# Low-part query tiles of the stick-breaking attention scores: one zero-padded full-height tile per head, with a larger query buffer pool

A Trainium2 kernel in Tile, reviewed for correctness before it was run.

## The reference

~~~python
import jax, jax.numpy as jnp
from jax import lax
import numpy as np
D_MODEL = 1024
BATCH = 1
SEQ = 1024
DEPTH = 2
MIX_WIDTH = D_MODEL
LRU_WIDTH = MIX_WIDTH // 2
LRU_HEADS = 8
LRU_HEAD_DIM = LRU_WIDTH // LRU_HEADS
LRU_CONV_WIDTH = 4
LRU_C = 8.0
SB_HEADS = 8
SB_HEAD_DIM = (MIX_WIDTH - LRU_WIDTH) // SB_HEADS
SB_WIDTH = SB_HEADS * SB_HEAD_DIM
Q_BLOCK = 128
IN_PROJ_WIDTH = 2 * LRU_WIDTH + 3 * SB_WIDTH
CONF_WIDTH = D_MODEL
CONF_CONV_WIDTH = 31
D_FF = 4 * D_MODEL
RMS_EPS = 1e-6
LN_EPS = 1e-5
N_EVEN = (DEPTH + 1) // 2
N_ODD = DEPTH // 2
kernel_name = "hybrid_rglru_stickbreak_conformer_trunk"
def rms_norm(x, g):
    xf = x.astype(jnp.float32)
    y = xf * lax.rsqrt(jnp.mean(xf * xf, axis=-1, keepdims=True) + RMS_EPS)
    return (y * g.astype(jnp.float32)).astype(x.dtype)
def layer_norm(x, g, b):
    xf = x.astype(jnp.float32)
    mu = jnp.mean(xf, axis=-1, keepdims=True)
    xc = xf - mu
    var = jnp.mean(xc * xc, axis=-1, keepdims=True)
    y = xc * lax.rsqrt(var + LN_EPS) * g.astype(jnp.float32) + b.astype(jnp.float32)
    return y.astype(x.dtype)
def causal_depthwise_conv(x, w, b):
    K, C = w.shape
    y = lax.conv_general_dilated(
        x, w[:, None, :].astype(x.dtype), window_strides=(1,), padding=[(K - 1, 0)],
        dimension_numbers=('NWC', 'WIO', 'NWC'), feature_group_count=C)
    return y + b
def rg_lru(x, gate_a_w, gate_a_b, gate_x_w, gate_x_b, lam):
    B, S, _ = x.shape
    xh = x.reshape(B, S, LRU_HEADS, LRU_HEAD_DIM)
    r = jax.nn.sigmoid(jnp.einsum('bshi,hij->bshj', xh, gate_a_w).reshape(B, S, LRU_WIDTH) + gate_a_b).astype(jnp.float32)
    i = jax.nn.sigmoid(jnp.einsum('bshi,hij->bshj', xh, gate_x_w).reshape(B, S, LRU_WIDTH) + gate_x_b).astype(jnp.float32)
    log_a = LRU_C * r * jax.nn.log_sigmoid(lam.astype(jnp.float32))
    a = jnp.exp(log_a)
    inp = jnp.sqrt(jnp.maximum(-jnp.expm1(2.0 * log_a), 0.0)) * (i * x.astype(jnp.float32))
    def combine(left, right):
        a_l, b_l = left
        a_r, b_r = right
        return a_l * a_r, a_r * b_l + b_r
    _, h = lax.associative_scan(combine, (a, inp), axis=1)
    return h.astype(x.dtype)
def stick_breaking_attention(q, k, v):
    B, S, H, Dh = q.shape
    scale = Dh ** -0.5
    out_blocks = []
    for blk in range(S // Q_BLOCK):
        q0 = blk * Q_BLOCK
        q1 = q0 + Q_BLOCK
        z = jnp.einsum('bthd,bshd->bhts', q[:, q0:q1].astype(jnp.float32),
                       k[:, :q1].astype(jnp.float32)) * scale
        t_pos = jnp.arange(q0, q1)[:, None]
        s_pos = jnp.arange(q1)[None, :]
        causal = s_pos < t_pos
        log_keep = jnp.where(causal, jax.nn.log_sigmoid(-z), 0.0)
        log_remain = lax.cumsum(log_keep, axis=3, reverse=True) - log_keep
        w = jnp.where(causal, jnp.exp(jax.nn.log_sigmoid(z) + log_remain), 0.0)
        out_blocks.append(jnp.einsum('bhts,bshd->bthd', w, v[:, :q1].astype(jnp.float32)))
    return jnp.concatenate(out_blocks, axis=1).astype(q.dtype)
def lru_sb_mixer(h, w_in, conv_w, conv_b, ga_w, ga_b, gx_w, gx_b, lam, w_out):
    B, S, _ = h.shape
    proj = h @ w_in
    gate, x_rec, q, k, v = jnp.split(
        proj, [LRU_WIDTH, 2 * LRU_WIDTH, 2 * LRU_WIDTH + SB_WIDTH, 2 * LRU_WIDTH + 2 * SB_WIDTH], axis=-1)
    x_rec = causal_depthwise_conv(x_rec, conv_w, conv_b)
    y_lru = jax.nn.gelu(gate) * rg_lru(x_rec, ga_w, ga_b, gx_w, gx_b, lam)
    y_sb = stick_breaking_attention(
        q.reshape(B, S, SB_HEADS, SB_HEAD_DIM),
        k.reshape(B, S, SB_HEADS, SB_HEAD_DIM),
        v.reshape(B, S, SB_HEADS, SB_HEAD_DIM)).reshape(B, S, SB_WIDTH)
    return jnp.concatenate([y_lru, y_sb], axis=-1) @ w_out
def conformer_conv_module(h, pw1_w, pw1_b, dw_w, dw_b, ln_g, ln_b, pw2_w, pw2_b):
    u = h @ pw1_w + pw1_b
    u = u[..., :CONF_WIDTH] * jax.nn.sigmoid(u[..., CONF_WIDTH:])
    u = causal_depthwise_conv(u, dw_w, dw_b)
    u = jax.nn.silu(layer_norm(u, ln_g, ln_b))
    return u @ pw2_w + pw2_b
def sq_relu_mlp(h, w1, w2):
    a = jax.nn.relu(h @ w1)
    return (a * a) @ w2
def setup_inputs(seed: int = 0) -> dict:
    key = jax.random.key(seed)
    ks = iter(jax.random.split(key, 40))
    f32 = jnp.float32
    def nrm(shape, fan_in):
        return jax.random.normal(next(ks), shape, f32) * (fan_in ** -0.5)
    def gain(shape):
        return 1.0 + 0.02 * jax.random.normal(next(ks), shape, f32)
    def bias(shape):
        return 0.02 * jax.random.normal(next(ks), shape, f32)
    x = jax.random.normal(next(ks), (BATCH, SEQ, D_MODEL), f32)
    ev_norm_g = gain((N_EVEN, D_MODEL))
    ev_w_in = nrm((N_EVEN, D_MODEL, IN_PROJ_WIDTH), D_MODEL)
    ev_conv_w = nrm((N_EVEN, LRU_CONV_WIDTH, LRU_WIDTH), LRU_CONV_WIDTH)
    ev_conv_b = bias((N_EVEN, LRU_WIDTH))
    ev_gate_a_w = nrm((N_EVEN, LRU_HEADS, LRU_HEAD_DIM, LRU_HEAD_DIM), LRU_HEAD_DIM)
    ev_gate_a_b = bias((N_EVEN, LRU_WIDTH))
    ev_gate_x_w = nrm((N_EVEN, LRU_HEADS, LRU_HEAD_DIM, LRU_HEAD_DIM), LRU_HEAD_DIM)
    ev_gate_x_b = bias((N_EVEN, LRU_WIDTH))
    u = jax.random.uniform(next(ks), (N_EVEN, LRU_WIDTH), f32, 0.9, 0.999)
    a0 = u ** (1.0 / LRU_C)
    ev_lam = jnp.log(a0) - jnp.log1p(-a0)
    ev_w_out = nrm((N_EVEN, MIX_WIDTH, D_MODEL), MIX_WIDTH)
    od_norm_g = gain((N_ODD, D_MODEL))
    od_pw1_w = nrm((N_ODD, D_MODEL, 2 * CONF_WIDTH), D_MODEL)
    od_pw1_b = bias((N_ODD, 2 * CONF_WIDTH))
    od_dw_w = nrm((N_ODD, CONF_CONV_WIDTH, CONF_WIDTH), CONF_CONV_WIDTH)
    od_dw_b = bias((N_ODD, CONF_WIDTH))
    od_ln_g = gain((N_ODD, CONF_WIDTH))
    od_ln_b = bias((N_ODD, CONF_WIDTH))
    od_pw2_w = nrm((N_ODD, CONF_WIDTH, D_MODEL), CONF_WIDTH)
    od_pw2_b = bias((N_ODD, D_MODEL))
    mlp_norm_g = gain((DEPTH, D_MODEL))
    mlp_w1 = nrm((DEPTH, D_MODEL, D_FF), D_MODEL)
    mlp_w2 = nrm((DEPTH, D_FF, D_MODEL), D_FF)
    final_g = gain((D_MODEL,))
    return {
        "x": x,
        "ev_norm_g": ev_norm_g, "ev_w_in": ev_w_in, "ev_conv_w": ev_conv_w, "ev_conv_b": ev_conv_b,
        "ev_gate_a_w": ev_gate_a_w, "ev_gate_a_b": ev_gate_a_b, "ev_gate_x_w": ev_gate_x_w,
        "ev_gate_x_b": ev_gate_x_b, "ev_lam": ev_lam, "ev_w_out": ev_w_out,
        "od_norm_g": od_norm_g, "od_pw1_w": od_pw1_w, "od_pw1_b": od_pw1_b, "od_dw_w": od_dw_w,
        "od_dw_b": od_dw_b, "od_ln_g": od_ln_g, "od_ln_b": od_ln_b, "od_pw2_w": od_pw2_w,
        "od_pw2_b": od_pw2_b,
        "mlp_norm_g": mlp_norm_g, "mlp_w1": mlp_w1, "mlp_w2": mlp_w2, "final_g": final_g,
    }
def reference(x, ev_norm_g, ev_w_in, ev_conv_w, ev_conv_b, ev_gate_a_w, ev_gate_a_b,
              ev_gate_x_w, ev_gate_x_b, ev_lam, ev_w_out,
              od_norm_g, od_pw1_w, od_pw1_b, od_dw_w, od_dw_b, od_ln_g, od_ln_b,
              od_pw2_w, od_pw2_b, mlp_norm_g, mlp_w1, mlp_w2, final_g):
    for layer in range(DEPTH):
        j = layer // 2
        if layer % 2 == 0:
            h = rms_norm(x, ev_norm_g[j])
            x = x + lru_sb_mixer(h, ev_w_in[j], ev_conv_w[j], ev_conv_b[j], ev_gate_a_w[j],
                                 ev_gate_a_b[j], ev_gate_x_w[j], ev_gate_x_b[j], ev_lam[j],
                                 ev_w_out[j])
        else:
            h = rms_norm(x, od_norm_g[j])
            x = x + conformer_conv_module(h, od_pw1_w[j], od_pw1_b[j], od_dw_w[j], od_dw_b[j],
                                          od_ln_g[j], od_ln_b[j], od_pw2_w[j], od_pw2_b[j])
        h = rms_norm(x, mlp_norm_g[layer])
        x = x + sq_relu_mlp(h, mlp_w1[layer], mlp_w2[layer])
    return rms_norm(x, final_g)
_drawn_inputs = setup_inputs
def setup_inputs(seed=0):
    import zlib
    import numpy as np
    out = dict(_drawn_inputs(seed))
    spreads = {}
    factors = {'ev_norm_g': 3.846,
     'ev_gate_a_b': 8.0,
     'ev_gate_x_b': 8.0,
     'od_norm_g': 107.708,
     'od_pw1_b': 105.272,
     'od_dw_b': 148.272,
     'od_ln_g': 200.0,
     'od_ln_b': 200.0,
     'od_pw2_b': 184.928,
     'final_g': 24.361,
     'mlp_norm_g': 8.0}
    for name, (base, spread) in spreads.items():
        noise = np.random.default_rng([zlib.crc32(name.encode()), seed]).standard_normal(out[name].shape)
        drawn = base * np.exp(spread * noise) if base else spread * noise
        out[name] = __import__('jax').numpy.asarray(drawn.astype(out[name].dtype))
    for name, factor in factors.items():
        out[name] = (out[name] * factor).astype(out[name].dtype)
    return out
~~~

## The kernel before

This version passed the check below.

~~~python
from contextlib import ExitStack, nullcontext
import concourse.bass as bass
import concourse.tile as tile
from concourse import mybir
from concourse.masks import make_identity
from concourse._compat import with_exitstack
F32 = mybir.dt.float32
F32R = mybir.dt.float32r
BF16 = mybir.dt.bfloat16
AF = mybir.ActivationFunctionType
ALU = mybir.AluOpType
PSUM = bass.MemoryType.PSUM
P = 128
D = 1024
S = 1024
C = 512
NCH = S // C
KT = D // P
NH = 2
TT = C // P
FF = 4096
KCONV = 31
HALO = KCONV - 1
G = 4
RMS_EPS = 1e-6
LN_EPS = 1e-5
@with_exitstack
def tile_hybrid_trunk(
    ctx: ExitStack,
    tc: tile.TileContext,
    x_in, ev_norm_g, ev_w_in, ev_conv_w, ev_conv_b, ev_gate_a_w, ev_gate_a_b,
    ev_gate_x_w, ev_gate_x_b, ev_lam, ev_w_out, od_norm_g, od_pw1_w, od_pw1_b,
    od_dw_w, od_dw_b, od_ln_g, od_ln_b, od_pw2_w, od_pw2_b, mlp_norm_g, mlp_w1,
    mlp_w2, final_g, out,
):
    nc = tc.nc
    V, A, T, Q = nc.vector, nc.scalar, nc.tensor, nc.gpsimd
    cp = ctx.enter_context(tc.tile_pool(name="cp", bufs=1))
    hp_ = ctx.enter_context(tc.tile_pool(name="hp", bufs=48))
    wp = ctx.enter_context(tc.tile_pool(name="wp", bufs=4))
    lp = ctx.enter_context(tc.tile_pool(name="lp", bufs=8))
    sp = ctx.enter_context(tc.tile_pool(name="sp", bufs=12))
    ps = ctx.enter_context(tc.tile_pool(name="ps", bufs=2, space=PSUM))
    def ht(name, dt=F32R):
        return hp_.tile([P, C], dt, tag="h", name=name)
    def hf(name):
        return ht(name, F32)
    def xt_(name, dt=F32):
        return ht(name, dt)
    def lt(name):
        return lp.tile([P, HALO + C], F32, tag="l", name=name)
    def mm_ps(name):
        return mmp[0].tile([P, C], F32, tag="mm", bufs=mmp[1], name=name)
    def m1_ps(name):
        return mmp[0].tile([P, C], F32, tag="m1", bufs=2, name=name)
    def tr_ps(name):
        return ps.tile([P, C], F32, tag="tr", bufs=2, name=name)
    ident = cp.tile([P, P], F32, name="ident")
    make_identity(nc, ident)
    ident_b = cp.tile([P, P], BF16, name="ident_b")
    make_identity(nc, ident_b)
    mask = cp.tile([P, P], BF16, name="mask")
    Q.memset(mask, 0.0)
    Q.affine_select(out=mask, in_=mask, pattern=[[-1, P]], compare_op=ALU.is_gt,
                    fill=-1e30, base=0, channel_multiplier=1)
    mhalf = cp.tile([P, 1], F32, name="mhalf")
    Q.memset(mhalf, -0.5)
    waiting, credit = [], [0.0]
    def paced(ins, n):
        credit[0] = credit[0] + n if waiting else 0.0
        while waiting and credit[0] >= 1:
            with tc.issue_after(ins.ins):
                waiting.pop(0)()
            credit[0] -= 1
    def raw_tile(name):
        return wp.tile([P, 2048], F32, tag="raw", bufs=2, name=name)
    def split_w(raw, name):
        hi = wp.tile([P, 1024], F32R, tag="wh", bufs=4, name=f"wh_{name}")
        lo = wp.tile([P, 1024], F32R, tag="wl", bufs=4, name=f"wl_{name}")
        A.copy(hi, raw)
        paced(V.tensor_tensor(lo, raw, hi.bitcast(F32), op=ALU.subtract), 1)
        return hi, lo
    def col_units(w, c0, c1, name):
        raw = raw_tile(f"raw_{name}")
        wk = w.rearrange("(k p) m -> p k m", p=P)
        if c1 == c0 + P:
            r3 = raw.rearrange("p (k m) -> p k m", k=KT)
            nc.sync.dma_start(r3, wk[:, :, c0:c0 + 2 * P])
            srcs = [r3[:, :, i * P:(i + 1) * P] for i in range(2)]
        else:
            r4 = raw.rearrange("p (i k m) -> p i k m", i=2, k=KT)
            srcs = [r4[:, i] for i in range(2)]
            for r, c in zip(srcs, (c0, c1)):
                nc.sync.dma_start(r, wk[:, :, c:c + P])
        def unit(i):
            hi = wp.tile([P, KT, P], F32R, tag="wh", bufs=4, name=f"wh_{name}{i}")
            lo = wp.tile([P, KT, P], F32R, tag="wl", bufs=4, name=f"wl_{name}{i}")
            A.copy(hi, srcs[i])
            paced(V.tensor_tensor(lo, srcs[i], hi.bitcast(F32), op=ALU.subtract), 2)
            return hi, lo
        return unit
    def row_load(w, k0, c0, name):
        raw = raw_tile(f"raw_{name}")
        ks = [k0 + i for i in range(4)] if isinstance(k0, int) else list(k0)
        i = 0
        while i < 4:
            n = 1
            while i + n < 4 and ks[i + n] == ks[i] + n:
                n += 1
            nc.sync.dma_start(raw[:, i * C:(i + n) * C].rearrange("p (k m) -> p k m", k=n),
                              w[ks[i] * P:(ks[i] + n) * P, c0:c0 + C].rearrange("(k p) m -> p k m", p=P))
            i += n
        return raw
    def row_unit(raw, i, name):
        hi, lo = split_w(raw[:, i * 1024:(i + 1) * 1024], f"{name}{i}")
        return [(hi[:, j * C:(j + 1) * C], lo[:, j * C:(j + 1) * C]) for j in range(2)]
    def row_units(w, k0, c0, name):
        raw = row_load(w, k0, c0, name)
        return row_unit(raw, 0, name) + row_unit(raw, 1, name)
    def mm3(acc, prs):
        n = len(prs)
        for i, ((lh, ll), (rh, rl)) in enumerate(prs):
            T.matmul(acc, ll, rh, start=(i == 0), stop=False)
            T.matmul(acc, lh, rl, start=False, stop=False)
            T.matmul(acc, lh, rh, start=False, stop=(i == n - 1))
    def colmm(acc, unit, hT):
        hi, lo = unit
        mm3(acc, [((hi[:, k, :], lo[:, k, :]), hT[k]) for k in range(KT)])
    def split(src, name):
        hi, lo = ht(f"{name}h"), ht(f"{name}l")
        A.copy(hi, src)
        V.tensor_tensor(lo, src, hi.bitcast(F32), op=ALU.subtract)
        return hi, lo
    def rstd_of(xt, junk, name, vector=False):
        rs = sp.tile([P, 1], F32, tag="rs", name=f"rs_{name}")
        if vector:
            st = sp.tile([P, NH, 6], F32, tag="st", name=f"nst_{name}")
            for h in range(NH):
                V.bn_stats(st[:, h, :], xt[h])
            mv = sp.tile([P, 2], F32, tag="mv", name=f"nmv_{name}")
            V.bn_aggr(mv, st)
            V.scalar_tensor_tensor(rs, mv[:, 0:1], mv[:, 0:1], mv[:, 1:2], op0=ALU.mult, op1=ALU.add)
            Q.tensor_scalar(rs, rs, RMS_EPS, None, op0=ALU.add)
        else:
            ss = sp.tile([P, 2], F32, tag="ss", name=f"ss_{name}")
            for h in range(NH):
                A.activation(junk, xt[h], AF.Square, accum_out=ss[:, h:h + 1])
            Q.tensor_tensor(rs, ss[:, 0:1], ss[:, 1:2], op=ALU.add)
            Q.tensor_scalar(rs, rs, 1.0 / D, RMS_EPS, op0=ALU.mult, op1=ALU.add)
        Q.tensor_tensor(rs, rs, mhalf, op=ALU.pow)
        return rs
    def norm(xt, g, g0, temp, name):
        res = []
        for _ in norm_parts(xt, g, g0, temp, name, TT, res):
            pass
        return res
    def norm_parts(xt, g, g0, temp, name, nt, res):
        rs = []
        for t0 in range(0, TT, nt):
            ts = slice(t0 * P, (t0 + nt) * P)
            for h in range(NH):
                xn = [temp(f"xn_{name}{h}{t}")[:, :C] for t in range(t0, t0 + nt)]
                for t in range(t0, t0 + nt):
                    if h == 0:
                        rs.append(rstd_of(xt[t], xn[t - t0], f"{name}{t}", name == "e0" and t % 2 == 1))
                    V.tensor_scalar(xn[t - t0], xt[t][h], rs[t], None, op0=ALU.mult)
                for kk in range(KT // NH):
                    k = h * (KT // NH) + kk
                    pt = tr_ps(f"nps_{name}{k}")[:, :nt * P]
                    for i in range(nt):
                        T.transpose(pt[:, i * P:(i + 1) * P], xn[i][:, kk * P:(kk + 1) * P], ident)
                    if t0 == 0:
                        res.append((ht(f"hh_{name}{k}"), ht(f"hl_{name}{k}")))
                    hi, lo = res[k]
                    gk = vec(g, g0 + k)
                    ins = A.activation(hi[:, ts], pt, AF.Identity, scale=gk)
                    ins2 = V.scalar_tensor_tensor(lo[:, ts], pt, gk, hi[:, ts].bitcast(F32), op0=ALU.mult,
                                                  op1=ALU.subtract)
                    yield ins, ins2
    def load_x(c, temp, name, ts=range(TT)):
        xt = []
        for t in ts:
            r = (c * TT + t) * P
            hs = [temp(f"{name}{c}{t}{h}") for h in range(NH)]
            for h in range(NH):
                nc.sync.dma_start(hs[h], x_in[0, r:r + P, h * C:(h + 1) * C])
            xt.append(hs)
        return xt
    def rows_into_x(acts, ws, h, xt, name):
        for t in range(TT):
            acc = mm_ps(f"o_{name}{t}")
            mm3(acc, [((a[0][:, t * P:(t + 1) * P], a[1][:, t * P:(t + 1) * P]), w)
                      for a, w in zip(acts, ws)])
            paced(V.tensor_tensor(xt[t][h], acc, xt[t][h], op=ALU.add), 1.5)
    def mlp(layer, hT, xt, name):
        acts, units = {}, {}
        def m1(f):
            if f % 2 == 0:
                units[f] = units[f + 1] = col_units(mlp_w1[layer], f * P, (f + 1) * P, f"w1{name}{f}")
            acc = m1_ps(f"m1_{name}{f}")
            colmm(acc, units[f](f % 2), hT)
            r = bt(f"r_{name}{f}")
            A.activation(r, acc, AF.Relu)
            hi, lo = bt(f"ah_{name}{f}", F32R), bt(f"al_{name}{f}", F32R)
            A.activation(hi, r, AF.Square)
            A.activation(r, r, AF.Square)
            paced(V.tensor_tensor(lo, r, hi.bitcast(F32), op=ALU.subtract), 2.5)
            acts[f] = (hi, lo)
        def m2(g, h):
            ws = row_units(mlp_w2[layer], g * G, h * C, f"w2{name}{g}{h}")
            rows_into_x([acts[g * G + i] for i in range(G)], ws, h, xt, f"{name}{g}{h}")
        NF = FF // P
        order = [(m1, f) for f in range(G)]
        for g in range(NG):
            n = (g + 1) * G
            order += [(m1, n)] if n < NF else []
            order += [(m2, g, 0), (m2, g, 1)]
            order += [(m1, f) for f in range(n + 1, min(n + G, NF))]
        return [(i, lambda s=s: s[0](*s[1:])) for i, s in enumerate(order)]
    NG = FF // (G * P)
    w_in = ev_w_in[0]
    y = [[None] * KT for _ in range(NCH)]
    dp = ctx.enter_context(tc.tile_pool(name="dp", bufs=1, space=bass.MemoryType.DRAM))
    with tc.tile_pool(name="p1", bufs=1) as p1, tc.tile_pool(name="ps1", bufs=1, space=PSUM) as ps1:
        mmp = (ps1, 2)
        def qt(name):
            return p1.tile([P, C], F32R, tag="q", bufs=7, name=name)
        def rt(name):
            return p1.tile([P, C], F32, tag="r", bufs=3, name=name)
        def at(name):
            return p1.tile([P, C + 8], F32, tag="a", bufs=6, name=name)
        def yt(name):
            return p1.tile([P, C], F32, tag="y", bufs=2, name=name)
        vecs = {}
        def load_vecs(groups, dma, name):
            rows = [(nm, ap.rearrange("a (k p) -> (a k) p", p=P)) for nm, ap in groups]
            nrow = sum(r.shape[0] for _, r in rows)
            t = cp.tile([P, nrow], F32, name=f"vec{name}")
            raw, off = lt(f"vraw{name}"), 0
            for nm, ap in rows:
                n = ap.shape[0]
                dma(raw[off:off + n, :P], ap)
                vecs[nm] = (t, off)
                off += n
            pt = tr_ps(f"vecps{name}")
            T.transpose(pt[:, :nrow], raw[:nrow, :P], ident[:nrow, :nrow])
            V.tensor_copy(t, pt[:, :nrow])
        def vec(nm, i):
            t, off = vecs[nm]
            return t[:, off + i:off + i + 1]
        NB = 2
        xa = load_x(0, xt_, "xa", range(NB))
        load_vecs([("ev_g", ev_norm_g)], nc.scalar.dma_start, "e")
        wraw = [row_load(w_in, 0, 2048, "v0")]
        xa += load_x(0, xt_, "xa", range(NB, TT))
        wraw.append(row_load(w_in, 4, 2048, "v1"))
        xa2 = load_x(1, xt_, "xa")
        vt, wv, hT = [], [], [[]]
        def v_cols(c, ts=range(TT)):
            for t in ts:
                acc = mm_ps(f"v{c}{t}")
                mm3(acc, [((hT[c][k][0][:, t * P:(t + 1) * P], hT[c][k][1][:, t * P:(t + 1) * P]), wv[k])
                          for k in range(KT)])
                v_ = xt_(f"vt{c}{t}")
                A.copy(v_, acc)
                vt.append(v_)
        for i, (ins, ins2) in enumerate(norm_parts(xa, "ev_g", 0, at, "e0", NB, hT[0])):
            if i < KT and i % 2 == 0:
                with ExitStack() as st:
                    if i >= KT // 2:
                        st.enter_context(tc.issue_after(ins.ins))
                        st.enter_context(tc.issue_after(ins2.ins))
                    wv.extend(row_unit(wraw[i // 4], i // 2 % 2, f"v{i // 4}"))
            if i % KT == KT - 1:
                v_cols(0, range(i // KT * NB, (i // KT + 1) * NB))
        hT.append(norm(xa2, "ev_g", 0, at, "e1"))
        v_cols(1)
        load_vecs([("conv_b", ev_conv_b), ("ga_b", ev_gate_a_b), ("gx_b", ev_gate_x_b), ("lam", ev_lam),
                   ("conv_w", ev_conv_w[0]), ("od_g", od_norm_g), ("mlp_g", mlp_norm_g),
                   ("pw1_b", od_pw1_b), ("dw_b", od_dw_b), ("ln_g", od_ln_g), ("ln_b", od_ln_b)],
                  nc.sync.dma_start, "r")
        dwT = cp.tile([P, KCONV * KT], F32, name="dwT")
        nr = KCONV * KT // 2
        dw_rows = od_dw_w[0].rearrange("t (k p) -> (t k) p", p=P)
        for h in range(2):
            draw = lt(f"draw{h}")
            nc.sync.dma_start(draw[:nr, :P], dw_rows[h * nr:(h + 1) * nr])
            pt = tr_ps("dwps")
            T.transpose(pt[:, :nr], draw[:nr, :P], ident[:nr, :nr])
            V.tensor_copy(dwT[:, h * nr:(h + 1) * nr], pt[:, :nr])
        lam = vecs["lam"][0][:, vecs["lam"][1]:vecs["lam"][1] + 4]
        lc = [cp.tile([P, 4], F32, name=f"lc{i}") for i in range(6)]
        V.tensor_scalar(lc[0], lam, -1.0, None, op0=ALU.mult)
        V.tensor_tensor(lc[0], lc[0], lam, op=ALU.min)
        V.memset(lc[1], 2.718281828459045)
        Q.tensor_tensor(lc[1], lc[1], lc[0], op=ALU.pow)
        V.tensor_scalar(lc[2], lc[1], 2.0, None, op0=ALU.add)
        V.reciprocal(lc[3], lc[2])
        V.tensor_tensor(lc[2], lc[1], lc[3], op=ALU.mult)
        V.tensor_tensor(lc[3], lc[2], lc[2], op=ALU.mult)
        V.tensor_scalar(lc[4], lc[3], 1.0 / 17.0, None, op0=ALU.mult)
        for d in (15.0, 13.0, 11.0, 9.0, 7.0, 5.0, 3.0):
            V.scalar_tensor_tensor(lc[4], lc[4], 1.0 / d, lc[3], op0=ALU.add, op1=ALU.mult)
        V.scalar_tensor_tensor(lc[4], lc[4], 1.0, lc[2], op0=ALU.add, op1=ALU.mult)
        V.tensor_scalar(lc[5], lam, 0.0, 4.0, op0=ALU.min, op1=ALU.mult)
        c4 = cp.tile([P, 4], F32, name="c4")
        V.scalar_tensor_tensor(c4, lc[4], -8.0, lc[5], op0=ALU.mult, op1=ALU.add)
        gaw, gxw = [p1.tile([P, 4, P], F32, name=n) for n in ("gaw", "gxw")]
        for gw, src in ((gaw, ev_gate_a_w), (gxw, ev_gate_x_w)):
            Q.memset(gw, 0.0)
            s4 = src[0].rearrange("(c h) i j -> h i c j", h=2)
            for h in range(2):
                nc.sync.dma_start(gw[h * 64:(h + 1) * 64, :, h * 64:(h + 1) * 64], s4[h])
        last = [None] * 4
        LAST = (3, 7)
        SETS = ((0, 1, 2, 4), (3, 5, 6, 7))
        def keep(c, k, t):
            y[c][k] = t
            if k not in LAST:
                y[c][k] = dp.tile([P, C], F32, name=f"yd{c}{k}")
                nc.sync.dma_start(y[c][k], t)
        def lru(m, xr, gt):
            xc = [lt(f"xc{m}{c}")[:, :C] for c in range(NCH)]
            nt, ig = [None] * NCH, [None] * NCH
            def decay(c):
                A.activation(xc[c], xr[c][:, 3:3 + C], AF.Identity, bias=vec("conv_b", m),
                             scale=vec("conv_w", 12 + m))
                for k in range(3):
                    V.scalar_tensor_tensor(xc[c], xr[c][:, k:k + C], vec("conv_w", 4 * k + m), xc[c],
                                           op0=ALU.mult, op1=ALU.add)
                pr = tr_ps(f"pr{m}{c}")
                T.matmul(pr, gaw[:, m, :], xc[c], start=True, stop=True)
                nt[c] = rt(f"nt{m}{c}")
                A.activation(nt[c], pr, AF.Sigmoid, bias=vec("ga_b", m))
                A.activation(nt[c], nt[c], AF.Tanh, scale=c4[:, m:m + 1])
                return A.activation(nt[c], nt[c], AF.Relu, scale=-1.0)
            def gate(c):
                pi = tr_ps(f"pi{m}{c}")
                T.matmul(pi, gxw[:, m, :], xc[c], start=True, stop=True)
                ig[c] = rt(f"ig{m}{c}")
                A.activation(ig[c], pi, AF.Sigmoid, bias=vec("gx_b", m))
                V.tensor_tensor(ig[c], ig[c], xc[c], op=ALU.mult)
            def gelu(c):
                gl = xc[c]
                A.activation(gl, gt[c], AF.Square, scale=0.044715 ** 0.5)
                V.scalar_tensor_tensor(gl, gl, 1.0, gt[c], op0=ALU.add, op1=ALU.mult)
                A.activation(gl, gl, AF.Tanh, scale=0.7978845608028654)
                V.scalar_tensor_tensor(gt[c], gl, 1.0, gt[c], op0=ALU.add, op1=ALU.mult)
            def scan(c):
                sq = xr[c][:, :C]
                A.activation(nt[c], nt[c], AF.Identity, bias=1.0)
                rc = xc[c]
                for b in range(4):
                    V.reciprocal(rc[:, b * P:(b + 1) * P], nt[c][:, b * P:(b + 1) * P])
                A.activation(nt[c], rc, AF.Identity, bias=-1.0, scale=2.0)
                V.scalar_tensor_tensor(sq, rc, 2.0, sq, op0=ALU.mult, op1=ALU.mult)
                V.tensor_tensor(ig[c], ig[c], sq, op=ALU.mult)
                hh = rc
                V.tensor_tensor_scan(hh, nt[c], ig[c], 0.0 if c == 0 else last[m], op0=ALU.mult, op1=ALU.add)
                if c < NCH - 1:
                    last[m] = sp.tile([P, 1], F32, tag=f"lh{m}", bufs=1, name=f"lh{m}{c}")
                    Q.tensor_copy(last[m], hh[:, C - 1:C])
                V.scalar_tensor_tensor(gt[c], gt[c], 0.5, hh, op0=ALU.mult, op1=ALU.mult)
                keep(c, m, gt[c])
            with tc.high_priority(offset=140):
                decay(0)
                gate(0)
                ins = decay(1)
            with tc.issue_after(ins.ins):
                for c in range(NCH):
                    A.activation(xr[c][:, :C], nt[c], AF.Sqrt)
            gelu(0)
            scan(0)
            gate(1)
            gelu(1)
            scan(1)
        def lru_cols(m):
            u = col_units(w_in, 512 + m * P, m * P, f"xg{m}")
            xr, gt = [], []
            for i in range(2):
                un = u(i)
                for c in range(NCH):
                    acc = mm_ps(f"xg{i}{m}{c}")
                    colmm(acc, un, hT[c])
                    t_ = lt(f"xgt{i}{m}{c}")
                    if i == 0:
                        A.copy(t_[:, 3:3 + C], acc)
                        if c == 0:
                            Q.memset(t_[:, 0:3], 0.0)
                        else:
                            Q.tensor_copy(t_[:, 0:3], xr[0][:, C:C + 3])
                        xr.append(t_)
                    else:
                        A.copy(t_[:, :C], acc)
                        gt.append(t_[:, :C])
            lru(m, xr, gt)
        def attention(c, hp, q1, q2, ks):
            av = ps1.tile([P, C], F32, tag="av", bufs=1, name=f"av{hp}{c}")
            order = None
            for tt in range(TT):
                n = (c * TT + tt + 1) * P
                carry = [None, None]
                hi_s = n
                while hi_s > 0:
                    lo_s = (hi_s - 1) // C * C
                    w = hi_s - lo_s
                    nb = w // P
                    diag = hi_s == n
                    wts = []
                    for j in range(2):
                        hs = slice(j * 64, j * 64 + 64)
                        nm = f"{c}{hp}{tt}{j}{lo_s}"
                        z = ps1.tile([P, C], F32, tag="z", bufs=3, name=f"z{nm}")
                        ts_, k_ = slice(tt * P, (tt + 1) * P), ks[lo_s // C][j]
                        with tc.high_priority(offset=1000):
                            T.matmul(z[:, :w], q1[j][:, ts_], k_[:, :w], start=True, stop=False)
                            T.matmul(z[:, :w], q2[hs, ts_], k_[hs, :w], start=False, stop=not diag)
                            if diag:
                                T.matmul(z[:, w - P:w], ident_b, mask, start=False, stop=True)
                        ke = at(f"ke{nm}")
                        with tc.high_priority(offset=1000):
                            A.activation(ke[:, :w], z[:, :w], AF.Sigmoid, scale=-0.125)
                            A.activation(z[:, :w], z[:, :w], AF.Sigmoid, scale=0.125)
                        ini = 1.0 if diag else carry[j]
                        if diag:
                            Q.memset(ke[:, w:w + 1], 1.0)
                        else:
                            Q.tensor_copy(ke[:, w:w + 1], ini)
                        V.tensor_tensor_scan(ke[:, :w][:, ::-1], ke[:, :w][:, ::-1], ke[:, :w][:, ::-1],
                                             ini, op0=ALU.mult, op1=ALU.bypass)
                        if lo_s > 0:
                            carry[j] = sp.tile([P, 1], F32, tag="carry", bufs=6, name=f"ca{nm}")
                            V.tensor_copy(carry[j], ke[:, 0:1])
                        V.tensor_tensor(ke[:, :w], z[:, :w], ke[:, 1:w + 1], op=ALU.mult)
                        pt = tr_ps(f"wt{nm}")
                        with tc.high_priority(offset=1000):
                            for b in range(nb):
                                T.transpose(pt[:, b * P:(b + 1) * P], ke[:, b * P:(b + 1) * P], ident)
                        A.copy(ke[:, :w], pt[:, :w])
                        wts.append(ke)
                    with tc.issue_after(order) if order is not None else nullcontext():
                        for b in range(nb):
                            for j in range(2):
                                hc = (2 * hp + j) * 64
                                ins = T.matmul(av[j * 64:j * 64 + 64, tt * P:(tt + 1) * P],
                                               vt[lo_s // P + b][:, hc:hc + 64], wts[j][:, b * P:(b + 1) * P],
                                               start=(diag and b == 0), stop=(lo_s == 0 and b == nb - 1))
                    order = ins.ins
                    hi_s = lo_s
            ys = yt(f"yt{hp}{c}")
            V.tensor_copy(ys, av)
            keep(c, 4 + hp, ys)
        def qk_cols(hp):
            u = col_units(w_in, 1024 + hp * P, 1536 + hp * P, f"qk{hp}")
            half = [slice(0, 64), slice(64, 128)]
            q1, q2, ks = [[], []], [], [[], []]
            un = u(0)
            for c in range(NCH):
                acc = mm_ps(f"q{hp}{c}")
                colmm(acc, un, hT[c])
                q1[c] = [qt(f"q1{hp}{c}{j}") for j in range(2)]
                q2.append(qt(f"q2{hp}{c}"))
                for j in range(2):
                    a, b = half[j], half[1 - j]
                    A.copy(q1[c][j][a], acc[a])
                    A.copy(q1[c][j][b], acc[a])
                    V.tensor_tensor(q2[c][a], acc[a], q1[c][j][a].bitcast(F32), op=ALU.subtract)
            un = u(1)
            for c in range(NCH):
                acc = mm_ps(f"k{hp}{c}")
                colmm(acc, un, hT[c])
                ks[c] = [xt_(f"ks{hp}{c}{j}", F32R) for j in range(2)]
                for j in range(2):
                    a, b = half[j], half[1 - j]
                    A.copy(ks[c][j][a], acc[a])
                    V.tensor_tensor(ks[c][j][b], acc[a], ks[c][j][a].bitcast(F32), op=ALU.subtract)
            for c in range(NCH):
                attention(c, hp, q1[c], q2[c], ks)
        for i in range(4):
            lru_cols(i)
            qk_cols(i)
        def out_proj(cs, i, h):
            ws = row_units(ev_w_out[0], SETS[i], h * C, f"wo{cs[0]}{i}{h}")
            for c in cs:
                rows_into_x([y[c][k] for k in SETS[i]], ws, h, x[c], f"wo{h}{c}")
        def split_y(i):
            for k in SETS[i]:
                for c in range(NCH):
                    if k not in LAST:
                        t_ = hf(f"yr{c}{k}")
                        nc.sync.dma_start(t_, y[c][k])
                        y[c][k] = t_
            for k in SETS[i]:
                for c in range(NCH):
                    y[c][k] = split(y[c][k], f"y{c}{k}")
        split_y(0)
        x = [load_x(c, xt_, "xr") for c in range(NCH)]
        for h in range(NH):
            out_proj((0, 1), 0, h)
        split_y(1)
        for h in range(NH):
            out_proj((0,), 1, h)
        hm = [norm(x[0], "mlp_g", 0, at, "m0")]
        for h in range(NH):
            out_proj((1,), 1, h)
    p2 = ctx.enter_context(tc.tile_pool(name="p2", bufs=1))
    ps2 = ctx.enter_context(tc.tile_pool(name="ps2", bufs=1, space=PSUM))
    mmp = (ps2, 4)
    def bt(name, dt=F32):
        return p2.tile([P, C], dt, tag="b", bufs=11, name=name)
    def ct(name):
        return p2.tile([P, C], F32, tag="c", bufs=9, name=name)
    halo = cp.tile([P, KT, HALO], F32, name="halo")
    def pw1(c, h1, u, cv, mps):
        w = od_pw1_w[0]
        for mp in mps:
            un = [col_units(w, D + m * P, m * P, f"pw{c}{m}") for m in (2 * mp, 2 * mp + 1)]
            for i in range(2):
                m = mp * 2 + i
                n = f"{c}{m}"
                acc = m1_ps(f"pg{n}")
                colmm(acc, un[i](0), h1)
                sg = bt(f"sg{n}")
                A.activation(sg, acc, AF.Sigmoid, bias=vec("pw1_b", KT + m))
                acc = m1_ps(f"pv{n}")
                colmm(acc, un[i](1), h1)
                t_ = lt(f"u{n}")
                ins = V.scalar_tensor_tensor(t_[:, HALO:], acc, vec("pw1_b", m), sg, op0=ALU.add, op1=ALU.mult)
                if c == 0:
                    Q.memset(t_[:, :HALO], 0.0)
                else:
                    V.tensor_copy(t_[:, :HALO], halo[:, m, :])
                if c < NCH - 1:
                    V.tensor_copy(halo[:, m, :], t_[:, C:])
                u.append(t_)
                paced(ins, 7)
            conv(c, (2 * mp, 2 * mp + 1), u, cv)
    def conv(c, ms, u, cv):
        for m in ms:
            o = ct(f"cv{c}{m}")
            A.activation(o, u[m][:, HALO:], AF.Identity, bias=vec("dw_b", m),
                         scale=dwT[:, HALO * KT + m:HALO * KT + m + 1])
            cv.append(o)
        for k in range(HALO):
            for m in ms:
                waiting.append(lambda k=k, m=m: V.scalar_tensor_tensor(
                    cv[m], u[m][:, k:k + C], dwT[:, k * KT + m:k * KT + m + 1], cv[m],
                    op0=ALU.mult, op1=ALU.add))
    def layer_norm(c, cv, s):
        xh = []
        def normed(t):
            st = sp.tile([P, NH, 6], F32, tag="st", name=f"st{c}{t}")
            pts = []
            for h in range(NH):
                pt = tr_ps(f"lt{c}{t}{h}")
                for kk in range(4):
                    T.transpose(pt[:, kk * P:(kk + 1) * P], cv[h * 4 + kk][:, t * P:(t + 1) * P], ident)
                V.bn_stats(st[:, h, :], pt)
                pts.append(pt)
            mv = sp.tile([P, 2], F32, tag="mv", name=f"mv{c}{t}")
            V.bn_aggr(mv, st)
            rs = sp.tile([P, 1], F32, tag="rs", name=f"lr{c}{t}")
            Q.tensor_scalar(rs, mv[:, 1:2], LN_EPS, None, op0=ALU.add)
            Q.tensor_tensor(rs, rs, mhalf, op=ALU.pow)
            nb = sp.tile([P, 1], F32, tag="nb", name=f"nb{c}{t}")
            V.scalar_tensor_tensor(nb, mv[:, 0:1], -1.0, rs, op0=ALU.mult, op1=ALU.mult)
            hs = []
            for h in range(NH):
                o = lt(f"xh{c}{t}{h}")[:, :C]
                A.activation(o, pts[h], AF.Identity, bias=nb, scale=rs)
                hs.append(o)
            xh.append(hs)
        def back(m):
            h, kk = divmod(m, 4)
            pt = tr_ps(f"lb{c}{m}")
            for t in range(TT):
                T.transpose(pt[:, t * P:(t + 1) * P], xh[t][h][:, kk * P:(kk + 1) * P], ident)
            sg = ct(f"ls{c}{m}")
            A.activation(sg, pt, AF.Sigmoid, bias=vec("ln_b", m), scale=vec("ln_g", m))
            v_ = ct(f"lv{c}{m}")
            A.activation(v_, pt, AF.Identity, bias=vec("ln_b", m), scale=vec("ln_g", m))
            V.tensor_tensor(v_, v_, sg, op=ALU.mult)
            s.append(split(v_, f"s{c}{m}"))
        return [lambda t=t: normed(t) for t in range(TT)] + [lambda m=m: back(m) for m in range(KT)]
    def pw2_bias(c):
        for h in range(NH):
            bb = ct(f"pw2b{c}{h}")
            nc.sync.dma_start(bb, od_pw2_b[:, h * C:(h + 1) * C].to_broadcast((P, C)))
            for t in range(TT):
                Q.tensor_tensor(x[c][t][h], x[c][t][h], bb, op=ALU.add)
    def pw2(c, s, kg, h):
        ws = row_units(od_pw2_w[0], kg * 4, h * C, f"q2{c}{kg}{h}")
        rows_into_x(s[kg * 4:kg * 4 + 4], ws, h, x[c], f"q2{c}{kg}{h}")
    def finish(c):
        fg = [ct(f"fg{c}{h}") for h in range(NH)]
        for h in range(NH):
            nc.sync.dma_start(fg[h], final_g[h * C:(h + 1) * C].rearrange("(a d) -> a d", a=1).to_broadcast((P, C)))
        for t in range(TT):
            o = [ct(f"fo{c}{t}{h}") for h in range(NH)]
            rs = rstd_of(x[c][t], o[0], f"f{c}{t}")
            r = (c * TT + t) * P
            for h in range(NH):
                V.scalar_tensor_tensor(o[h], x[c][t][h], rs, fg[h], op0=ALU.mult, op1=ALU.mult)
                nc.sync.dma_start(out[0, r:r + P, h * C:(h + 1) * C], o[h])
    def steps(todo, n=None, between=()):
        between = list(between)
        while between and waiting:
            waiting.pop(0)()
        n = 1000 if n is None else 1 if n < 0 else 7 + n * (G + 2)
        while todo and todo[0][0] <= n:
            todo.pop(0)[1]()
            if between:
                between.pop(0)()
        for st in between:
            st()
    hm.append(None)
    a0 = mlp(0, hm[0], x[0], "a0")
    steps(a0, -1)
    hm[1] = norm(x[1], "mlp_g", 0, ct, "m1")
    steps(a0)
    b0 = mlp(0, hm[1], x[1], "b0")
    steps(b0, -1)
    h1a = norm(x[0], "od_g", 0, ct, "oa")
    pw2_bias(0)
    steps(b0, 0)
    ua, ub, ca, cb, sa, sb = [], [], [], [], [], []
    pw1(0, h1a, ua, ca, range(KT // 2))
    steps(b0, 5)
    steps(b0, None, layer_norm(0, ca, sa))
    pw2(0, sa, 0, 0)
    h1b = norm(x[1], "od_g", 0, ct, "ob")
    pw2(0, sa, 0, 1)
    pw2(0, sa, 1, 0)
    pw2(0, sa, 1, 1)
    pw1(1, h1b, ub, cb, [0])
    h2a = norm(x[0], "mlp_g", KT, ct, "ma")
    pw2_bias(1)
    pw1(1, h1b, ub, cb, range(1, KT // 2))
    a1 = mlp(1, h2a, x[0], "a1")
    steps(a1, 4)
    steps(a1, 6, layer_norm(1, cb, sb))
    for kg in range(2):
        for h in range(NH):
            pw2(1, sb, kg, h)
    h2b = norm(x[1], "mlp_g", KT, ct, "mb")
    steps(a1)
    finish(0)
    b1 = mlp(1, h2b, x[1], "b1")
    steps(b1)
    finish(1)
_INS = ["x", "ev_norm_g", "ev_w_in", "ev_conv_w", "ev_conv_b", "ev_gate_a_w", "ev_gate_a_b",
        "ev_gate_x_w", "ev_gate_x_b", "ev_lam", "ev_w_out", "od_norm_g", "od_pw1_w", "od_pw1_b",
        "od_dw_w", "od_dw_b", "od_ln_g", "od_ln_b", "od_pw2_w", "od_pw2_b", "mlp_norm_g",
        "mlp_w1", "mlp_w2", "final_g"]
_OUTS = [((1, 1024, 1024), "float32")]
def kernel(**inputs):
    import numpy as _np
    import concourse.bacc as _bacc
    import concourse.tile as _tile
    from concourse import mybir as _mybir
    from concourse.bass_utils import run_bass_kernel_spmd as _run
    nc = _bacc.Bacc("TRN2", target_bir_lowering=False, num_devices=1)
    arrays, args = {}, []
    for name in _INS:
        a = _np.ascontiguousarray(inputs[name])
        arrays[f"in_{name}_dram"] = a
        args.append(nc.dram_tensor(f"in_{name}_dram", a.shape, _mybir.dt.from_np(a.dtype), kind="ExternalInput").ap())
    for i, (shape, dtype) in enumerate(_OUTS):
        dt = _mybir.dt.from_np(_np.dtype(dtype))
        args.append(nc.dram_tensor(f"out_{i}_dram", shape, dt, kind="ExternalOutput").ap())
    with _tile.TileContext(nc, schedule_with_timeline_sim=True) as tc:
        tile_hybrid_trunk(tc, *args)
    r = _run(nc, [arrays], core_ids=[0])
    got = tuple(r.results[0][f"out_{i}_dram"] for i in range(len(_OUTS)))
    return got[0]
~~~

## The change

The score of each head is a split-precision product: the rounded query times both parts of the key, plus the query remainder times the rounded key. The change gives each head of a pair its own 128-partition remainder tile, with the remainder in the head's half and zeros in the other half. The second score matmul then contracts all 128 partitions, like the first, instead of a 64-partition slice. The `q` tag grows from 7 to 9 slots to hold the two extra tiles per head pair.

~~~diff
--- before.py
+++ after.py
@@ -223,9 +223,9 @@
     dp = ctx.enter_context(tc.tile_pool(name="dp", bufs=1, space=bass.MemoryType.DRAM))
     with tc.tile_pool(name="p1", bufs=1) as p1, tc.tile_pool(name="ps1", bufs=1, space=PSUM) as ps1:
         mmp = (ps1, 2)
         def qt(name):
-            return p1.tile([P, C], F32R, tag="q", bufs=7, name=name)
+            return p1.tile([P, C], F32R, tag="q", bufs=9, name=name)
         def rt(name):
             return p1.tile([P, C], F32, tag="r", bufs=3, name=name)
         def at(name):
             return p1.tile([P, C + 8], F32, tag="a", bufs=6, name=name)
@@ -407,15 +407,14 @@
                     nb = w // P
                     diag = hi_s == n
                     wts = []
                     for j in range(2):
-                        hs = slice(j * 64, j * 64 + 64)
                         nm = f"{c}{hp}{tt}{j}{lo_s}"
                         z = ps1.tile([P, C], F32, tag="z", bufs=3, name=f"z{nm}")
                         ts_, k_ = slice(tt * P, (tt + 1) * P), ks[lo_s // C][j]
                         with tc.high_priority(offset=1000):
                             T.matmul(z[:, :w], q1[j][:, ts_], k_[:, :w], start=True, stop=False)
-                            T.matmul(z[:, :w], q2[hs, ts_], k_[hs, :w], start=False, stop=not diag)
+                            T.matmul(z[:, :w], q2[j][:, ts_], k_[:, :w], start=False, stop=not diag)
                             if diag:
                                 T.matmul(z[:, w - P:w], ident_b, mask, start=False, stop=True)
                         ke = at(f"ke{nm}")
                         with tc.high_priority(offset=1000):
@@ -458,14 +457,15 @@
             for c in range(NCH):
                 acc = mm_ps(f"q{hp}{c}")
                 colmm(acc, un, hT[c])
                 q1[c] = [qt(f"q1{hp}{c}{j}") for j in range(2)]
-                q2.append(qt(f"q2{hp}{c}"))
+                q2.append([qt(f"q2{hp}{c}{j}") for j in range(2)])
                 for j in range(2):
                     a, b = half[j], half[1 - j]
+                    Q.memset(q2[c][j][b].bitcast(F32), 0.0)
                     A.copy(q1[c][j][a], acc[a])
                     A.copy(q1[c][j][b], acc[a])
-                    V.tensor_tensor(q2[c][a], acc[a], q1[c][j][a].bitcast(F32), op=ALU.subtract)
+                    V.tensor_tensor(q2[c][j][a], acc[a], q1[c][j][a].bitcast(F32), op=ALU.subtract)
             un = u(1)
             for c in range(NCH):
                 acc = mm_ps(f"k{hp}{c}")
                 colmm(acc, un, hT[c])
~~~

## The check

The check is the build for the chip, then a run in the instruction-level simulator with its race detector on. The run must end, and the outputs must be finite and agree with the reference within bounds. The ways it can end:

A. it passes
B. a data race: two accesses to the same memory (SBUF, PSUM or DRAM) that nothing orders, a PSUM bank conflict among them
C. a semaphore race: a wait that different increments can meet, or an increment or clear that is not ordered with a wait and can change what the wait sees
D. deadlock or hang: instructions wait on each other for ever, whether the build finds the cycle, the simulator stops, or the run times out
E. NaN or inf turns up in an output or on the way
F. wrong values: finite, but they differ from the reference by more than the check allows
G. a read of memory that was never written or still holds another tile's data, or an access out of bounds
H. the build refuses the kernel: no space, an operand or instruction that the hardware rules do not allow, or a check of the builder such as low-precision accumulation
I. the chip stops the program with an error

## The review, before the run

**Values.** `ks[c][j]` holds the rounded key in half `a` and the key remainder in half `b`. The old term was `q2[hs] · k_[hs]`, with `hs` equal to half `a` of head `j`. The new term is `q2[j][a] · k_hi + 0 · k_lo`, the same sum. Both halves of the key tile are finite, so the zeros add nothing.

**Coverage.** `Q.memset(q2[c][j][b].bitcast(F32), 0.0)` writes 64 partitions and `V.tensor_tensor(q2[c][j][a], ...)` the other 64. The two ranges start at 0 or 64 and swap with `j`. No byte that the matmul reads is left unwritten.

**Ordering.** GpSimd and VectorE write disjoint halves and TensorE reads both. Tile tracks all three accesses, so it makes the waits. GpSimd touches only SBUF here. The subtraction has one PSUM input and one SBUF input, both starting at the same partition.

**PSUM.** The tags are unchanged. `z` still opens with `start=True` on the same columns, and the later matmuls accumulate into it.

**Slots of tag `q`.** Each `qk_cols` now takes 4 `q1` and 4 `q2` tiles, 8 against 9 slots (before, 6 against 7). The first writes come in the order q2[0][0], q1[0][0], q2[0][1], q1[0][1], then the same for chunk 1. The next pair's second tile waits for `attention(0, hp, ...)` to free chunk 0. That attention needs only tiles written earlier and no `mm` accumulator, so no cycle appears.

**SBUF space.** This deserves the least trust. Bytes per partition, by pool:
- `hp`: 48 × 2048 = 98304.
- `wp`: raw 2 × 8192, `wh` 4 × 4096, `wl` 4 × 4096, together 49152.
- `lp`: 8 × 542 × 4 = 17344.
- `cp`: 512 + 256 + 256 + 4 + 32 + 384 + 992 + 96 + 16 + 960 (`halo`) = 3508.
- `sp`: 904 (`st` 576, the rest small).
- These stay open throughout: 169212.
- `p1` before: q 14336, r 6144, a 12480, y 4096, `gaw` and `gxw` 4096, together 41152. The total was 210364.
- `p1` after: q becomes 9 × 2048 = 18432, so `p1` is 45248. The total is 214460.

The Trainium skill, "SBUF — State Buffer", gives 224 KiB active per partition, less 16 KiB of DMA-descriptor scratch, so about 208 KiB = 212992 bytes. The old total fits with 2628 bytes to spare. The new one is over by 1468 bytes before any padding.

If small tiles were rounded to 32 bytes, the old total would be about 212288, only some 700 bytes under the limit, and the new one about 216384. `p2` is sized alike, with 11 × 2048 + 9 × 2048 = 40960 beside the old 41152. That agrees with bufs tuned up to the ceiling. Nothing else shrinks to pay for the extra 4096 bytes. Leaving out `halo`, which is made after `p1` closes, still gives 213500, which is too much.

The kernel would fit only if the allocator handed out the scratch area as well.

**Operand rule.** Every other tile that feeds a float32r matmul is written through its F32R dtype, and `bitcast(F32)` appears elsewhere only on reads. The memset writes half of an F32R matmul operand as plain F32. Zero is exact in either format, so values do not suffer, but a builder check that float32r operands come from float32r writers could refuse it. This is a second, weaker route to the same outcome.

**Numerics.** The accuracy is that of the version before.

Chances: A 0.15, B 0.01, C 0.01, D 0.03, E 0.01, F 0.02, G 0.01, H 0.75, I 0.01.

Forecast: H

## The result

The version was refused by the build.

~~~text
ValueError: Not enough space for pool "p1" with 44.1875 kb per partition, max_allocated=0 in MemoryType.SB. There was 40.71875 kb per partition left
  Pool allocated at kernel.py:224
  line 672, in kernel: tile_hybrid_trunk(tc, *args)
~~~

## The repair

A later version passed the same check. Against the failing version:

~~~diff
--- before.py
+++ after.py
@@ -224,13 +224,13 @@
     with tc.tile_pool(name="p1", bufs=1) as p1, tc.tile_pool(name="ps1", bufs=1, space=PSUM) as ps1:
         mmp = (ps1, 2)
         def qt(name):
-            return p1.tile([P, C], F32R, tag="q", bufs=9, name=name)
+            return p1.tile([P, C], F32R, tag="q", bufs=8, name=name)
         def rt(name):
-            return p1.tile([P, C], F32, tag="r", bufs=3, name=name)
+            return p1.tile([P, C], F32, tag="r", bufs=4, name=name)
         def at(name):
             return p1.tile([P, C + 8], F32, tag="a", bufs=6, name=name)
         def yt(name):
-            return p1.tile([P, C], F32, tag="y", bufs=2, name=name)
+            return p1.tile([P, C], F32, tag="r", bufs=4, name=name)
         vecs = {}
         def load_vecs(groups, dma, name):
             rows = [(nm, ap.rearrange("a (k p) -> (a k) p", p=P)) for nm, ap in groups]
~~~

## Which parts matter

Each of these was run through the same check:

- only the part of the repair at lines 227 to 229 (from `return p1.tile([P, C], F32R, tag="q", bufs=9, name=name)`) of the failing version: was refused by the build, as before
- only the part of the repair at lines 233 to 233 (from `return p1.tile([P, C], F32, tag="y", bufs=2, name=name)`) of the failing version: was refused by the build ("AssertionError: In a pool, same tags must have the same bufs, align_bytes and offset, but bufs 4 != 3 or align_bytes 32 != 32 or offset None != None for r /   line 481, in tile_hybrid_trunk: qk_cols(i) /   line 478, in qk_cols: attention(c, hp, q1[c], q2[c], ks)")

## Why

The fault is the one size change, `tag="q", bufs=9` in place of `bufs=7`, with nothing else made smaller. A `q` tile is 512 float32r elements, or 2048 bytes per partition. Two more slots therefore add 4096 bytes to pool `p1`.

The tool's figures follow directly. After the change, per partition, `p1` holds:
- `q`: 9 × 2048 = 18432
- `r`: 3 × 2048 = 6144
- `a`: 6 × 520 × 4 = 12480
- `y`: 2 × 2048 = 4096
- `gaw` and `gxw`: 2 × 2048 = 4096

The sum is 45248 bytes, which is the message's 44.1875 kb. The message gives 40.71875 kb left, or 41696 bytes. The pool is 3552 bytes too large. Before the change it needed 41152 bytes (40.1875 kb). Against the same remainder, that left only 544 bytes of slack, too little for even one more `q` slot.

The `p1` pool competes with `cp`, `hp`, `wp`, `lp` and `sp`, all entered on `ctx` and open for the whole kernel. `p2` is entered only after the `with` block of `p1` ends.

The repair returns the 4096 bytes in two halves. `bufs=8` for `q` gives back 2048. Moving `yt` onto tag `r` and raising `r` from 3 to 4 slots turns five slots of `r` and `y` into four, giving back another 2048. The new sum is 16384 + 8192 + 12480 + 4096 = 41152 bytes, the size of the version that passed before. This cures the fault: the footprint really shrinks and no check is bypassed.

The runs of parts show that neither part that was run stands alone:
- Lines 227 to 229 alone set `q` to 8 and `r` to 4 but leave `y` with its own two slots. The sum is 16384 + 8192 + 12480 + 4096 + 4096 = 45248, exactly the failing size. It was refused as before.
- Line 233 alone puts `yt` on tag `r` with `bufs=4` while `rt` still says 3. The builder stops at "bufs 4 != 3".

The remaining edits of the change are not what the build refuses, though the two extra `q2` tiles are why the tag was given more slots. The per-head `q2` tiles, `Q.memset(q2[c][j][b].bitcast(F32), 0.0)` and the 128-partition matmul stay in the repaired version, which passes.

By arithmetic, `q` at 8 with `r` and `y` untouched would need 43200 bytes, which is still too many (not run). `q` at 7 would fit by size, but one `qk_cols` call makes eight such tiles. Whether that schedules is not settled (not run). Also not settled is how the other pools come to leave exactly 41696 bytes. Counting them with every tile rounded to 32 bytes, under a limit of 208 KiB, gives 41856, which is 160 more.

## On a chip

Nothing reaches the chip, because the build stops before there is a program to run. The limit is more than a formality: the Trainium skill, "SBUF — State Buffer", gives 224 KiB active per partition on trn2 with 16 KiB reserved for DMA descriptors, and the review's unpadded total already exceeds the rest. What forcing such a layout would do was not run.

## The review in hindsight

The forecast was right, and the deciding step was the table of bytes per partition. Its `p1` figure of 45248 is the tool's 44.1875 kb exactly, and "Nothing else shrinks to pay for the extra 4096 bytes" is the cause.

The margin is the looser part. "The old total fits with 2628 bytes to spare" leaves out padding; the message implies 544. The review's second estimate, with small tiles rounded to 32 bytes, was "some 700 bytes" and much nearer. The later assertion does name `align_bytes 32`.

The doubt under "Operand rule" did not come true. The repaired version keeps the F32 memset on half of a float32r operand, and the build accepts it.

## What to carry to other kernels

When a change raises `bufs`, multiply it out in bytes per partition and add up every pool open at the same time, rounding each tile up to the alignment. A kernel that already passes may have only a few hundred bytes free, as here with 544, so one extra 2 KiB slot needs a saving elsewhere, here of at least 1504 bytes. When slots are recovered by merging two tags, change every `tile()` call of the shared tag to the same `bufs`, and check that the new total really falls: raising one tag while the other keeps its slots can cancel the saving exactly.
